# A change to a kernel

A Trainium2 kernel in raw Bass. Each change is traced through the code before it is run; then its result is given, and at the end why.

## The inputs

From the reference program:

~~~python
D_MODEL = 1024
BATCH = 1
SEQ = 1024
DEPTH = 2
N_META = 16
HEAD_DIM = 64
N_HEADS = D_MODEL // HEAD_DIM
N_A_LAYERS = DEPTH // 2
N_B_LAYERS = DEPTH - N_A_LAYERS
DECAY_LORA = 64
ICLR_LORA = 64
VRES_LORA = 32
Q_BLOCK = 128
NORM_EPS = 1e-6
GN_EPS = 64e-5
A_IN_WIDTH = 4 * D_MODEL + DECAY_LORA + ICLR_LORA
kernel_name = "yoco_rwkv7_fox_hybrid"
_drawn_inputs = setup_inputs
def setup_inputs(seed: int = 0) -> dict:
    key = jax.random.key(seed)
    ks = iter(jax.random.split(key, 40))
    D, H, NA, NB = D_MODEL, N_HEADS, N_A_LAYERS, N_B_LAYERS
    def nrm(shape, scale):
        return scale * jax.random.normal(next(ks), shape, jnp.float32)
    def unif(shape):
        return jax.random.uniform(next(ks), shape, jnp.float32, 0.05, 0.95)
    return {
        "x": nrm((BATCH, SEQ, D), 1.0),
        "meta_tokens": nrm((N_META, D), 1.0),
        "a_norm": 1.0 + nrm((NA, D), 0.1),
        "a_w_in": nrm((NA, D, A_IN_WIDTH), D ** -0.5),
        "a_shift_mu": unif((NA, A_IN_WIDTH)),
        "a_vres_down": nrm((NA - 1, D, VRES_LORA), D ** -0.5),
        "a_vres_mu": unif((NA - 1, VRES_LORA)),
        "a_vres_up": nrm((NA - 1, VRES_LORA, D), VRES_LORA ** -0.5),
        "a_vres_bias": 0.5 + nrm((NA - 1, D), 0.1),
        "a_decay_up": nrm((NA, DECAY_LORA, D), 0.5 * DECAY_LORA ** -0.5),
        "a_decay_bias": -0.5 + nrm((NA, D), 0.5),
        "a_iclr_up": nrm((NA, ICLR_LORA, D), ICLR_LORA ** -0.5),
        "a_iclr_bias": nrm((NA, D), 0.1),
        "a_k_k": 0.85 + nrm((NA, D), 0.05),
        "a_k_a": 1.0 + nrm((NA, D), 0.05),
        "a_r_k": nrm((NA, D), 0.1),
        "a_gn_w": 1.0 + nrm((NA, D), 0.1),
        "a_gn_b": nrm((NA, D), 0.02),
        "a_w_out": nrm((NA, D, D), 0.5 * D ** -0.5),
        "kv_norm": 1.0 + nrm((D,), 0.1),
        "kv_w": nrm((D, 2 * D + H), D ** -0.5),
        "kv_f_bias": 3.0 + nrm((H,), 0.5),
        "k_norm": 1.0 + nrm((HEAD_DIM,), 0.1),
        "b_norm": 1.0 + nrm((NB, D), 0.1),
        "b_w_in": nrm((NB, D, 2 * D), D ** -0.5),
        "b_q_norm": 1.0 + nrm((NB, HEAD_DIM), 0.1),
        "b_w_out": nrm((NB, D, D), 0.5 * D ** -0.5),
    }
def setup_inputs(seed=0):
    import zlib
    import numpy as np
    out = dict(_drawn_inputs(seed))
    spreads = {}
    factors = {'meta_tokens': 3.75,
     'a_decay_up': 3.6,
     'a_iclr_bias': 5.31,
     'a_k_k': 8.0,
     'a_k_a': 4.152,
     'a_gn_b': 8.0,
     'kv_norm': 4.775,
     'kv_f_bias': 2.835,
     'k_norm': 8.0,
     'b_norm': 4.862,
     'b_q_norm': 7.581}
    for name, (base, spread) in spreads.items():
        noise = np.random.default_rng([zlib.crc32(name.encode()), seed]).standard_normal(out[name].shape)
        drawn = base * np.exp(spread * noise) if base else spread * noise
        out[name] = __import__('jax').numpy.asarray(drawn.astype(out[name].dtype))
    for name, factor in factors.items():
        out[name] = (out[name] * factor).astype(out[name].dtype)
    return out
~~~

## The kernel

This version passes the check below. Parts that the changes do not touch are left out, as marked.

~~~python
from contextlib import ExitStack
import numpy as np
import concourse.bass as bass
from concourse import mybir
F32 = mybir.dt.float32
F32R = mybir.dt.float32r
BF16 = mybir.dt.bfloat16
ALU = mybir.AluOpType
ACT = mybir.ActivationFunctionType
AX = mybir.AxisListType
P = 128
D = 1024
SEQ = 1024
META = 16
T = SEQ + META
HD = 64
H = D // HD
KO = D // P
SEG = 348
TP = 3 * SEG
CH = 64
NT = 9
OFF = NT * P - T
TW = OFF + TP
LORA = 64
A_COLS = 4 * D + 2 * LORA
RMS_EPS = 1e-6
GN_EPS = 64e-5
KK_FLOOR = 1e-12
C_DECAY = float(np.exp(-0.5)) / 2
LN_SCALE = 2.0 ** 20
MASKED = -1e30
SCALE = HD ** -0.5
(Q_MUR, Q_MUK, Q_MUV, Q_MUZ, Q_DB, Q_IB, Q_KK, Q_KA, Q_RK, Q_GW, Q_GB,
 Q_NR, Q_NK, Q_NV, Q_NZ, Q_HDB, Q_HIB, Q_NKA) = range(18)
NQ = 18
ROW_LORA, ROW_AN, ROW_KVN, ROW_BN, ROW_KN, ROW_QN, NROWS = 88, 89, 97, 105, 113, 114, 115
C_LORA = NQ * KO
C_AN, C_KVN, C_BN, C_KN, C_QN, C_NLORA = (C_LORA + 1, C_LORA + 9, C_LORA + 17, C_LORA + 25,
                                          C_LORA + 26, C_LORA + 27)
NCOLS = C_LORA + 28
# ... lines 42 to 50 left out
        self.w_loaded0 = sem("w_loaded0")
        self.w_loaded1 = sem("w_loaded1")
        self.w_scaled = sem("w_scaled")
        self.w_hi = sem("w_hi")
        self.w_half = sem("w_half")
        self.w_lo = sem("w_lo")
# ... lines 57 to 165 left out
        self.b_done = sem("b_done")
        self.b_evac = sem("b_evac")
        self.hn_sq = sem("hn_sq")
# ... lines 169 to 199 left out
def build(nc, x, meta, rows, w_in, up, w_out, kv_w, f_bias, b_w_in, b_w_out, ident_d, masks_d, levels_d,
          causal_d, out):
    ctx = ExitStack()
    with ctx:
        def sb(name, shape, dt=F32):
            return ctx.enter_context(nc.sbuf_tensor(name, shape, dt))
        S = Signals(lambda name: ctx.enter_context(nc.semaphore(name)))
        X_LOADED = (S.x_loaded0, S.x_loaded1, S.x_loaded2, S.x_loaded3)
        W_LOADED = (S.w_loaded0, S.w_loaded1)
        O_LOADED, FIN_STORED = (S.o_loaded0, S.o_loaded1), (S.fin_stored0, S.fin_stored1)
        XT_LOADED = (S.xt_loaded0, S.xt_loaded1)
        P_DONE, P_MASKED = (S.p_done0, S.p_done1), (S.p_masked0, S.p_masked1)
        X_DONE, X_COPIED = (S.x_done0, S.x_done1), (S.x_copied0, S.x_copied1)
        H_LOADED, C_ROWS = (S.h_loaded0, S.h_loaded1), (S.c_rows0, S.c_rows1)
        xt_scr = nc.dram_tensor("xt_scr", (P, KO * TP), F32, kind="Internal").ap()
        oa_scr = nc.dram_tensor("oa_scr", (KO, P, TP), F32, kind="Internal").ap()
        ob_scr = nc.dram_tensor("ob_scr", (KO, P, SEQ), F32, kind="Internal").ap()
        c_scr = nc.dram_tensor("c_scr", (H, 2, TP), F32, kind="Internal").ap()
# ... lines 218 to 231 left out
        EPS_RMS, EPS_GN, LN_BACK = (cst[:, i:i + 1] for i in range(3))
        xh = sb("xh", [P, KO, TP], F32R)
        xl = sb("xl", [P, KO, TP], F32R)
        wr = sb("wr", [P, 2, KO, P])
        wh = sb("wh", [P, 4, KO, P], F32R)
        wl = sb("wl", [P, 4, KO, P], F32R)
        gp = sb("gp", [P, 2])
        ARENA = 24288
        with nc.sbuf_tensor("arena", [P, ARENA], F32) as arena:
# ... lines 241 to 246 left out
        EXTRA = slice(HD, HD + 3)
        ARENA_B = 13848
        arena_b = sb("arena_b", [P, ARENA_B])
        chi, clo = (a[:, 2:4, :, :].rearrange("p s k c -> p (s k c)")[:, 0:TP] for a in (wh, wl))
        ps = ctx.enter_context(nc.psum_tensor("ps", [P, 8, 512], F32))
        at = [0]
        def carve(n):
            at[0] += n
            assert at[0] <= ARENA, at[0]
            return arena[:, at[0] - n:at[0]]
        def carve_b(n):
            at[0] += n
            assert at[0] <= ARENA_B, at[0]
            return arena_b[:, at[0] - n:at[0]]
# ... lines 261 to 269 left out
        SEG_T = [(0, META + 2 * P)] + [(META + i * P, META + (i + 2) * P) for i in (2, 4, 6)]
        NSEG, SW = len(SEG_T), META + 2 * P
# ... lines 272 to 296 left out
        kb, qb, zb, vb, bsq, brs, zg = (carve_b(TP) for _ in range(7))
# ... lines 298 to 311 left out
        G = [ps[:, 0:3, 0:SEG], ps[:, 3:6, 0:SEG]]
        GO = [ps[:, 1:4, 0:SEG], ps[:, 4:7, 0:SEG]]
        def seg3(a):
            return a.rearrange("p (c t) -> p c t", c=3)
        def param(c, n=1):
            return params[:, c:c + n]
        def q(i):
            return pp[:, i:i + 1]
        def f32(a):
            return a.bitcast(F32)
        TILE_TOK = [META] + [P] * KO
        TILE_AT = [0] + [META + P * i for i in range(KO)]
        STATS = ((0, 4), (4, NT))
        PARTS_X = [(0, 4), (4, 7), (7, NT)]
        PART_T = [(TILE_AT[a], TILE_AT[b - 1] + TILE_TOK[b - 1]) for a, b in PARTS_X]
        N_XN = len(PARTS_X) * KO
        N_XL = N_XN // 2
        tmp_x = [sq2[i // 2][:, (i % 2) * TP // 2:(i % 2 + 1) * TP // 2] for i in range(4)]
        N_A = 1
        N_AO = N_A + 4 * KO
        N_F = N_AO + KO
        N_B = N_F + 1
        N_BO = N_B + 4 * KO
        A_ORDER = [Q_MUK, Q_MUV, Q_MUR, Q_MUZ]
        UNITS = [(qb_, kt) for qb_ in range(2) for kt in range(4 * qb_ + 5)]
        NU = len(UNITS)
        def unit(w):
            qb_, kt = UNITS[w]
            q0 = max(qb_ * 512, kt * P - META)
            n_q = qb_ * 512 + 512 - q0
            off = META + q0 - kt * P
            return min(P, T - kt * P), q0, n_q, off, max(0, min(P - off, n_q))
        KSEG = [(t, i, 512 * i, min(512 * i + 512, META + (t + 1) * P)) for t in range(KO)
                for i in range(-(-(META + (t + 1) * P) // 512))]
        NS = len(KSEG)
        L_VROW1, L_K, L_SK, L_Q, L_SQ, L_V, L_VROW0, L_Z = 0, 2, 5, 8, 11, 14, 17, 19
        NCH = 22
        B_G, B_SM, B_ST, B_PV = (0, 1), (2, 3), (4, 5), (6, 7)
        def chunk(p, local):
            return NCH * p + NCH - 2 + local
        GROUPS = [(0, 1), (2, 3), (4,), (5, 6), (7, 8), (9, 10), (11, 12), (13,)]
        def sumsq_bank(i, n_):
            return B_SM[i] if i < 2 else B_G[n_ % 2]
        M_FIRST = 8
        def proj(j, i, *between):
            return [("proj", j, i, 0), *between, ("proj", j, i, 1)]
        def order(e, more):
            maxima = iter([("smax", 1 - e, i) for i in range(NS)])
            def m(n):
                return [next(maxima) for _ in range(n)]
            fill = [[] for _ in GROUPS]
            if e == 0:
                fill[0] = [("vrow", 1, 0), ("vrow", 1, 1), ("stackk", 1), ("stackq", 1)]
                if more:
                    fill[1] = proj(0, 0)
                    fill[2] = m(2) + proj(0, 1, *m(2))
                    fill[3] = m(2) + proj(0, 2, *m(2))
                    fill[4] = ([("sumsq", 0, i) for i in range(3)] + [("den", 1), ("rsq", 0)] + proj(1, 0, *m(2)) + m(1))
                    fill[5] = [("norm", 0)] + m(2) + proj(1, 1, *m(1))
                    fill[6] = [("maxrow", 1)] + proj(1, 2) + [("gated", 1)]
                    fill[7] = [("gate",)]
                else:
                    fill[1] = [("wsplit",)]
                    fill[2] = m(3)
                    fill[3] = m(3) + [("orow", 0)]
                    fill[4] = m(3) + [("den", 1), ("orow", 1)]
                    fill[5] = m(3) + [("gated", 1), ("orow", 2)]
                    fill[6] = m(2) + [("gate",), ("orow", 3)]
                    fill[7] = [("maxrow", 1)]
            elif more:
                fill[0] = [("sumsq", 1, i) for i in range(3)] + [("den", 0), ("rsq", 1)] + proj(2, 0) + [("stackk", 0)]
                fill[1] = proj(2, 1) + [("norm", 1), ("stackq", 0)]
                fill[2] = proj(2, 2) + [("gated", 0)]
                fill[3] = [("vrow", 0, 0), ("vrow", 0, 1)] + m(2) + proj(3, 0, *m(2))
                fill[4] = m(2) + proj(3, 1, *m(2))
                fill[5] = m(2) + [("proj", 3, 2, 0)] + m(2)
                fill[6] = m(2) + [("wsplit",)]
                fill[7] = [("maxrow", 0), ("proj", 3, 2, 1)]
            else:
                for i in range(3):
                    fill[1 + i] = [("orow", 4 + i)]
                fill[2] = [("den", 0), ("gated", 0)] + fill[2]
            steps = [("scores", e, 0)]
            for g in range(len(GROUPS)):
                steps += fill[g]
                if g + 1 < len(GROUPS):
                    steps += [("scores", e, g + 1)]
                steps += [("weighted", e, g)]
            return steps
        def first_round():
            def of(j):
                return sum([proj(j, i) for i in range(3)], [])
            return (of(0) + [("sumsq", 0, i) for i in range(3)] + [("rsq", 0), ("norm", 0), ("forget",)]
                    + of(1) + [("sumsq", 1, i) for i in range(3)] + [("rsq", 1), ("norm", 1)]
                    + [("stackk", 0)] + proj(2, 0) + proj(2, 1) + [("stackq", 0)] + proj(2, 2)
                    + [("vrow", 0, i) for i in range(2)]
                    + [("smax", 0, i) for i in range(5)] + of(3)
                    + [("smax", 0, i) for i in range(5, NS)] + [("maxrow", 0)])
        LEVELS = 6
        B_SY, B_R, B_P, B_M, B_GA = 0, (1, 2), 3, (4, 5), (6, 7)
        XT_, X_ = 0, 1
# ... lines 413 to 415 left out
        S_COLS, Y_AT, META_AT = slice(0, CH), 4 * CH, 6 * CH
        HALVES = (slice(0, CH), slice(CH, P))
        A_BA, A_BR, A_KA, A_KR = (slice(i * CH, (i + 1) * CH) for i in range(4))
        R_A, R_B, R_K, R_V, R_Q = range(5)
        AFTER_A = 3 * 4 * KO
        def head(e):
            return slice(e * HD, (e + 1) * HD)
        def tiles(s_):
            return [(0, 2 * s_ + 1), (1, 2 * s_ + 2)] + ([(2, 0)] if s_ == 0 else [])
        def blocks(s_):
            return [(2 * j + e, j, e) for j, _ in tiles(s_) for e in range(2)]
        def far(x, c):
            return HALVES[c if x == 0 else 1 - c]
        def p_cols(x, n=1):
            return slice(AT_0 + x * CH, AT_0 + (x + n) * CH)
        def xt_cols(nb, x, n=1):
            return slice(AT_0 + (x - nb) * CH, AT_0 + (x - nb + n) * CH)
        def local_cols(u):
            c0 = (u if u < 3 else 2 - u % 2) * P
            return slice(c0, c0 + P)
        def tiles_before(p, s_):
            return NT * p + (2 * s_ + 1 if s_ else 0)
        def unit_back(p, s_, n):
            return (p, s_ - n) if s_ >= n else (p - 1, s_ - n + NSEG)
        def level(p, s_, l):
            return 3 * (NSEG * p + s_) + l % 3
        PARTS = ((0, 3), (3, 6), (6, KO))
        FRONT_IN = [[("decay",), ("k", 0)],
# ... lines 444 to 450 left out
        FRONT_ONLY = ([("low",)] + FRONT_IN[0] + FRONT_IN[1] + [("first", 2, 0), ("first", 2, 1)] + FRONT_IN[2]
                      + [("first", 3, 0), ("first", 3, 1)] + sum(FRONT_IN[3:6], []) + [("rsqrt",)]
                      + sum(FRONT_IN[6:], []))
        EARLY = [[], [("p", 0)], [("x", 0), ("q",)], [("p", 1)], [("x", 1)], [("p", 2)], [("x", 2)], []]
        LATE = [[("p", 3)], [("x", 3)], [("p", 4)], [("x", 4)], [("p", 5)], [("x", 5)], [("wu",)], [("mm",)]]
        BOTH = [[], [("px", 0, 3)], [("px", 4, 0)], [("px", 1, 4)], [("px", 5, 1)], [("px", 2, 5)], [("wx",)], []]
        CHAIN = [[("chain", 1)], [("chain", 2)], [("chain", 3)], [("y",)], [], [], [], []]
# ... lines 458 to 493 left out
        def last_round_order():
            steps, row = [], 0
            for st_ in round_order(NSEG - 1, True, True, True, False, False):
                steps.append(st_)
                if st_[0] in ("x", "wu"):
                    steps.append(("orow", row))
                    row += 1
            return steps
        def tail_order():
            pieces = [("ao", m, k) for k in range(KO - 1) for m in range(2)]
            steps = []
            for st_ in round_order(1, False, False, True, False, False):
                steps.append(st_)
                if st_[0] in ("chain", "y", "gn1"):
                    steps.append(pieces.pop(0))
            return steps + pieces
        block = ctx.enter_context(nc.Block())
        @block.sync
        def _(sp_):
# ... lines 513 to 518 left out
            for t in range(2, NT, 2):
                if t >= 4:
                    sync.wait_ge(X_LOADED[t % 4], 16 * (t // 4))
                sync.dma_start(xrow[t], x[(t - 1) * P:t * P, :]).then_inc(X_LOADED[t % 4], 16)
            def load_w(n, src, slot, wait):
                if wait is not None:
                    sync.wait_ge(S.w_lo, wait)
                    if not isinstance(wait, int):
                        sync.sem_inc(S.w_asked, 1)
                sync.dma_start(wr[:, slot, :, 0:src.shape[2]], src).then_inc(W_LOADED[slot], 16)
            wi = w_in.rearrange("(k p) n -> p k n", p=P)
            kvw = kv_w.rearrange("(k p) n -> p k n", p=P)
# ... lines 531 to 570 left out
            def load_h(m):
                if m >= 2:
                    sync.wait_ge(S.fin_sum, m - 1)
                sync.dma_start(hres[m % 2], xt_scr[:, m * TP + META:m * TP + T]).then_inc(H_LOADED[m % 2], 16)
# ... lines 575 to 587 left out
        def _(pool):
# ... lines 589 to 600 left out
            for i in range(1, N_XN, 2):
                (t0, t1), k = PART_T[i // KO], i % KO
                pool.wait_ge(S.x_hi, i + 1)
                pool.tensor_tensor(xl[:, k, t0:t1], tmp_x[i % 4][:, 0:t1 - t0], f32(xh[:, k, t0:t1]), ALU.subtract)\
                    .then_inc(S.setup_pool, 1)
            def scale_w(slot, gain, loaded, width=P):
                pool.wait_ge(W_LOADED[slot], loaded)
                pool.tensor_tensor(wr[:, slot, :, 0:width], wr[:, slot, :, 0:width],
                                   param(gain, KO).unsqueeze(2).to_broadcast([P, KO, width]),
                                   ALU.mult).then_inc(S.w_scaled, 1)
            def round_pool(p, s_, steps):
                F, n3 = NSEG * p + s_ + 1, NSEG * p + s_ - 3
# ... lines 613 to 616 left out
                for st_ in steps:
# ... lines 618 to 620 left out
                    if kind == "decay":
                        pool.wait_ge(S.cumlog, F + 1)
                        pool.tensor_tensor(lw[:, 0:n], cum[:, 0:n], lw[:, 0:n], ALU.subtract).then_inc(S.cum_before, 1)
                    elif kind == "kraw":
                        pool.wait_ge(S.k_mix, F + 1)
# ... lines 626 to 639 left out
                    elif kind == "split":
                        j, half = st_[1:]
                        k = slice(4 * half, 4 * half + 4)
                        if half:
                            pool.wait_ge(S.w_hi, 4 * p + 4 + N_A + j + 1)
                        else:
                            pool.wait_ge(S.w_half, 4 * p + 4 + j + 1)
                        lo_ = pool.tensor_tensor(wl[:, j, k, :], wr[:, (N_A + j) % 2, k, :], f32(wh[:, j, k, :]),
                                                 ALU.subtract)
                        if half:
                            lo_.then_inc(S.w_lo, 1)
                    elif kind == "gn3":
                        pair, sg = unit_back(p, s_, 3)
# ... lines 653 to 681 left out
            pool.dma_start(xt_scr, h_t.rearrange("p k t -> p (k t)")).then_inc(S.h_stored, 16)
            def scale_b(q_, j):
                scale_w((N_B + j) % 2, (C_KVN, C_BN)[j % 2], 32 * q_ + 16 * ((N_B + j) // 2 + 1))
            scale_b(0, 0)
# ... lines 686 to 692 left out
            pool.wait_ge(S.x_lo, N_XL + 2 * KO)
            pool.wait_ge(S.w_scaled, 4)
            for e in range(2):
                for a in (kb2[e], qb2[e], qc2[e]):
                    pool.memset(f32(a[EXTRA, :]), 1.0).then_inc(S.setup_bp, 1)
            pool.wait_ge(S.setup_bp, 6)
            for e in range(2):
                pool.memset(f32(qc2[e][HD:HD + 1, :]), 0.0).then_inc(S.setup_bp, 1)
            pool.wait_ge(S.setup_bp, 8)
            pool.wait_ge(S.c_stored, 32)
            pool.sem_inc(S.ob_free, 1)
            def store_ob(p, e):
                pool.wait_ge(S.o_gated, 2 * p + e + 2)
                pool.dma_start(ob_scr[p][head(e), :], ob[head(e), :]).then_inc(S.ob_stored, 16)
                pool.wait_ge(S.ob_stored, 16 * (2 * p + e) + 16)
                pool.sem_inc(S.ob_free, 1)
            scale_b(0, 3)
            scale_b(1, 0)
            for p in range(KO - 1):
                scale_b(p + 1, 1)
                scale_b(p + 1, 2)
                if p:
                    store_ob(p - 1, 1)
                scale_b(p + 1, 3)
                store_ob(p, 0)
                if p + 2 < KO:
                    scale_b(p + 2, 0)
            pool.wait_ge(W_LOADED[N_BO % 2], 16 * (N_BO // 2 + 1))
            pool.wait_ge(S.w_scaled, 1 + 4 * KO)
            pool.sem_inc(S.w_scaled, 1)
            store_ob(KO - 2, 1)
            store_ob(KO - 1, 0)
            store_ob(KO - 1, 1)
        @block.scalar
        def _(act):
            def split_hi(slot, loaded, scaled, hi_free, width=P, slot_hi=None):
                if scaled is None:
                    act.wait_ge(W_LOADED[slot], loaded)
                else:
                    act.wait_ge(S.w_scaled, scaled)
                if hi_free is not None:
                    act.wait_ge(S.proj_done, hi_free + AFTER_A)
                act.activation(wh[:, slot if slot_hi is None else slot_hi, :, 0:width], wr[:, slot, :, 0:width], ACT.Copy).then_inc(S.w_hi, 1)
            def normalise():
                act.wait_ge(S.h_sumsq, len(PARTS_X) + 1)
                act.activation(seg3(rstd), G[0], ACT.Ln, scale=1.0 / D, bias=EPS_RMS).then_inc(S.h_ln, 1)
                act.wait_ge(S.h_ln, 3)
                act.activation(rstd, rstd, ACT.Exp, scale=-0.5).then_inc(S.h_rstd, 1)
                for k in range(KO):
                    act.wait_ge(S.xn_mul, N_XN + k + 1)
                    act.activation(xh[:, k, :], sq2[k % 2], ACT.Copy).then_inc(S.x_hi, 1)
            def split_a(q_, j, half, after):
                act.wait_ge(W_LOADED[(N_A + j) % 2], 32 * q_ + 16 * ((N_A + j) // 2 + 1))
                if after is not None:
                    act.wait_ge(S.proj_done, after)
                k = slice(4 * half, 4 * half + 4)
                act.activation(wh[:, j, k, :], wr[:, (N_A + j) % 2, k, :], ACT.Copy)\
                    .then_inc(S.w_hi if half else S.w_half, 1)
            def load_x(t):
                act.dma_start(xrow[t], x[(t - 1) * P:t * P, :]).then_inc(X_LOADED[t % 4], 16)
# ... lines 753 to 795 left out
            def split_row(r, k):
                act.wait_ge(O_LOADED[k % 2], 16 * (KO // 2 * (r // 2) + k // 2 + 1))
                src = osq[k % 2] if r == 1 else obq[k % 2]
                act.activation(xh[:, k, 0:src.shape[1]], src, ACT.Copy).then_inc(S.x_hi, 1)
            def round_act_a(p, s_, steps):
# ... lines 801 to 809 left out
                def mu(j, name):
                    act.wait_ge(S.proj_done, 4 * F + j + 2)
                    if not begin:
                        act.wait_ge(S.shifted, 4 * F - 4 + j + 2)
                        act.wait_ge(S.mu_done, 4 * F - 4 + j + 2)
                    m = n + 2 if s1 else n
                    act.activation(mut[j][:, 1:m], ps[:, B_GA[(0, 1, 0, 0)[j]], 0:m - 1], ACT.Copy, scale=q(name))\
                        .then_inc(S.mu_done, 1)
                def copy_up(pair):
                    src = upall[:, pair * P:(pair + 1) * P] if isinstance(pair, int) else upall[:, bass.ds(pair * P, P)]
                    act.activation(upf, src, ACT.Copy).then_inc(S.up_copied, 1)
                for st_ in steps:
# ... lines 822 to 862 left out
                    elif kind == "kraw":
# ... lines 864 to 871 left out
                        if not begin:
                            act.wait_ge(S.b_tilde, F)
                        act.activation(sq[:, 0:n], kk[:, 0:n], ACT.Square).then_inc(S.kk_sq, 1)
                    elif kind == "r":
                        mu(2, Q_MUR)
# ... lines 877 to 934 left out
                    elif kind == "gn1":
# ... lines 936 to 938 left out
                        act.wait_ge(S.gn_scaled, i + 1)
                        act.activation(gsq[:, 0:g1 - g0], y_t[:, g0:g1], ACT.Square).then_inc(S.gn_sq, 1)
            act.sem_inc(S.gn_ln, 1)
            act.wait_ge(S.setup_dve, 25)
# ... lines 943 to 961 left out
            for m in range(KO):
# ... lines 963 to 965 left out
                act.wait_ge(S.res_added, m + 1)
                if m >= 3:
                    act.wait_ge(S.h_acc, m - 2)
                act.activation(sq2[m % 2] if m else rstd, h_t[:, m, :], ACT.Square).then_inc(S.h_sq, 1)
            n = N_F
            split_hi(n % 2, None, 1, n - 1, H)
            split_hi((N_B + 0) % 2, None, 2, N_B - 2)
            normalise()
            def split_b(p, j):
                act.wait_ge(S.w_scaled, 4 * p + 6 + j)
                act.wait_ge(S.b_done, NCH * p + (15, 20, 25, 31)[j])
                act.activation(wh[:, (N_B + j) % 2, :, :], wr[:, (N_B + j) % 2, :, :], ACT.Copy).then_inc(S.w_hi, 1)
            def round_act(p, steps, c_next):
                first = p < 0
                for st_ in steps:
                    kind = st_[0]
                    if kind == "wsplit":
                        if p == KO - 1:
                            act.wait_ge(W_LOADED[(N_BO + 1) % 2], 16 * ((N_BO + 1) // 2 + 1))
                            act.wait_ge(S.b_done, NCH * KO - 2)
                            act.activation(wh[:, (N_BO + 1) % 2, :, :], wr[:, (N_BO + 1) % 2, :, :], ACT.Copy)\
                                .then_inc(S.w_hi, 1)
                        else:
                            split_b(p + 1, 0)
                    elif kind == "orow":
                        if st_[1] == 0:
                            act.wait_ge(S.b_done, NCH * KO - 2)
                        split_row(3, st_[1])
                    elif kind == "proj":
# ... lines 995 to 1000 left out
                                split_b(p, j + 1)
                        if half == 0:
                            continue
                        act.wait_ge(S.b_done, n_ + 1)
                        if i == 0 and not first:
                            if j < 2:
                                act.wait_ge(S.stacked, 10 * p + (6, 10)[j])
                            elif j == 3:
                                act.wait_ge(S.bz_gate, p + 1)
                        bank = i if first and j == 0 else B_G[(i + (L_K, L_Q, L_V, L_Z)[j]) % 2]
                        act.activation((kb, qb, vb, zb)[j][:, i * SEG:(i + 1) * SEG], ps[:, bank, 0:SEG],
                                       ACT.Copy).then_inc(S.b_evac, 1)
                        if i == 2 and j < 2:
                            act.wait_ge(S.b_evac, n_ + 1)
                            if j:
                                act.wait_ge(S.b_done, chunk(p, L_SK) + 3)
                            act.activation(bsq, (kb, qb)[j], ACT.Square).then_inc(S.hn_sq, 1)
                    elif kind == "sumsq":
                        j, i = st_[1:]
                        local = (L_SK, L_SQ)[j] + i
                        n_ = chunk(p, local)
                        act.wait_ge(S.b_done, n_ + 1)
                        if i == 0 and not (first and j == 0):
                            act.wait_ge(S.hn_full, 2 * p + 2 + j)
                        act.activation(brs[:, i * SEG:(i + 1) * SEG], ps[:, sumsq_bank(i, local), 0:SEG], ACT.Ln,
                                       scale=1.0 / HD, bias=EPS_RMS).then_inc(S.b_evac, 1)
                    elif kind == "den":
                        n_ = 2 * (p - st_[1]) + st_[1]
                        if n_ >= 0:
                            act.wait_ge(S.pv_read, 2 * n_ + 2)
                            act.activation(den[head(st_[1]), :], den[head(st_[1]), :], ACT.Ln).then_inc(S.d_ln, 1)
                            if ("rsq", 1 - st_[1]) not in steps:
                                act.wait_ge(S.d_ln, n_ + 1)
                                act.activation(den[head(st_[1]), :], den[head(st_[1]), :], ACT.Exp, scale=-1.0)\
                                    .then_inc(S.d_recip, 1)
# ... lines 1036 to 1044 left out
                    elif kind == "rsq":
                        j = st_[1]
                        act.wait_ge(S.b_evac, chunk(p, (L_SK, L_SQ)[j]) + 3)
                        act.activation(brs, brs, ACT.Exp, scale=-0.5).then_inc(S.hn_rstd, 1)
                        n_ = 2 * p - 1 + j
                        if ("den", 1 - j) in steps and n_ >= 0:
                            act.wait_ge(S.d_ln, n_ + 1)
                            act.activation(den[head(1 - j), :], den[head(1 - j), :], ACT.Exp, scale=-1.0)\
                                .then_inc(S.d_recip, 1)
                    elif kind == "stackk":
# ... lines 1055 to 1061 left out
                        act.wait_ge(S.hn_full, 2 * q_ + 1)
                        act.activation(ka[e][d, :], kb[d, :], ACT.Copy).then_inc(S.st_hi, 1)
                    elif kind == "stackq":
                        e = st_[1]
                        q_ = p + 1 - e
                        d = slice(e * HD, (e + 1) * HD)
                        act.wait_ge(S.hn_full, 2 * q_ + 2)
                        act.activation(qa[e][d, :], qb[d, :], ACT.Copy).then_inc(S.st_hi, 1)
                    elif kind == "vrow":
                        e, i = st_[1:]
                        local = (L_VROW0, L_VROW1)[e] + i
                        act.wait_ge(S.b_done, chunk(p, local) + 1)
                        if p + e > 0:
                            act.wait_ge(S.pv_done, NU * (2 * p + 1 - e))
                        c = slice(e * HD, (e + 1) * HD)
                        bank = ps[:, B_G[local % 2], :]
                        if i == 0:
                            act.activation(vflat[e][:, 0:7, c], bank[:, 0:7 * HD].rearrange("p (t c) -> p t c", c=HD),
                                           ACT.Copy).then_inc(S.b_evac, 1)
                        else:
                            act.activation(vflat[e][:, 7, c], bank[:, 0:HD], ACT.Copy)
                            act.activation(vflat[e][0:META, 8, c], bank[0:META, HD:2 * HD], ACT.Copy)\
                                .then_inc(S.b_evac, 1)
                    elif kind == "gate":
                        act.wait_ge(S.o_gated, 2 * p + 1)
                        act.wait_ge(S.b_evac, chunk(p - 1, L_Z) + 3)
                        act.activation(zg, zb, ACT.Tanh, scale=0.5).then_inc(S.bz_tanh, 1)
                    elif kind == "maxrow":
# ... lines 1090 to 1095 left out
                    elif kind == "scores":
                        e, g = st_[1:]
                        for i, w in enumerate(GROUPS[g]):
                            n_k, q0, n_q, _, _ = unit(w)
                            n_ = NU * (2 * p + e) + w
                            act.wait_ge(S.st_done, n_ + 1)
                            if n_ >= 4:
                                act.wait_ge(S.pv_done, n_ - 3)
                            act.activation(pt[n_ % 4][0:n_k, 0:n_q], ps[0:n_k, B_ST[i], 0:n_q], ACT.Exp,
                                           scale=SCALE).then_inc(S.p_exp, 1)
# ... lines 1106 to 1136 left out
        def _(dve):
            def split_lo(slot, n, width=P, raw=None):
                dve.wait_ge(S.w_hi, n + 1)
                dve.tensor_tensor(wl[:, slot, :, 0:width], wr[:, slot if raw is None else raw, :, 0:width],
                                  f32(wh[:, slot, :, 0:width]), ALU.subtract).then_inc(S.w_lo, 1)
            def normalise():
                dve.wait_ge(S.h_rstd, 3)
                def lo(k):
                    dve.wait_ge(S.x_hi, N_XN + KO + k + 1)
                    dve.tensor_tensor(xl[:, k, :], sq2[k % 2], f32(xh[:, k, :]), ALU.subtract).then_inc(S.x_lo, 1)
                for k in range(KO):
                    if k >= 2:
                        lo(k - 2)
                        dve.wait_ge(S.x_lo, N_XL + KO + k - 1)
                    dve.tensor_tensor(sq2[k % 2], h_t[:, k, :], rstd, ALU.mult).then_inc(S.xn_mul, 1)
                lo(KO - 2)
                lo(KO - 1)
            def row_diag(t):
                n = TILE_TOK[t]
                dve.tensor_scalar(diag[t][0:n, 0:n], ident[0:n, 0:n], row_stat[0:n, t:t + 1], None, ALU.mult)\
                    .then_inc(S.x_diag, 1)
            def x_normed(i):
                c, k = i // KO, i % KO
                t0, t1 = PART_T[c]
                dve.wait_ge(S.h_sumsq, c + 1)
                if i >= 4 and i % 2:
                    dve.wait_ge(S.setup_pool, 6 + (i - 4) // 2 + 1)
                elif i >= 4:
                    dve.wait_ge(S.x_lo, (i - 4) // 2 + 1)
                dve.scalar_tensor_tensor(tmp_x[i % 4][:, 0:t1 - t0], h_t[:, k, t0:t1], param(C_AN + k),
                                         ps[:, 4 + c, 0:t1 - t0], ALU.mult, ALU.mult).then_inc(S.xn_mul, 1)
            def x_low(i):
                (t0, t1), k = PART_T[i // KO], i % KO
                dve.wait_ge(S.x_hi, i + 1)
                dve.tensor_tensor(xl[:, k, t0:t1], tmp_x[i % 4][:, 0:t1 - t0], f32(xh[:, k, t0:t1]), ALU.subtract)\
                    .then_inc(S.x_lo, 1)
# ... lines 1173 to 1243 left out
            def split_lo_a(q_, j, half):
                k = slice(4 * half, 4 * half + 4)
                if half:
                    dve.wait_ge(S.w_hi, 4 * q_ + N_A + j + 1)
                else:
                    dve.wait_ge(S.w_half, 4 * q_ + j + 1)
                lo_ = dve.tensor_tensor(wl[:, j, k, :], wr[:, (N_A + j) % 2, k, :], f32(wh[:, j, k, :]), ALU.subtract)
                if half:
                    lo_.then_inc(S.w_lo, 1)
# ... lines 1253 to 1262 left out
            def split_row(r, k):
                dve.wait_ge(S.x_hi, N_XN + KO * (r - 1) + k + 1)
                src = osq[k % 2] if r == 1 else obq[k % 2]
                dve.tensor_tensor(xl[:, k, 0:src.shape[1]], src, f32(xh[:, k, 0:src.shape[1]]), ALU.subtract)\
                    .then_inc(S.x_lo, 1)
# ... lines 1268 to 1278 left out
                def shift(out_, j, keep):
                    dve.wait_ge(S.mu_done, 4 * F + j + 2)
                    c = slice(2, n + 2) if s1 else slice(0, n)
                    dve.scalar_tensor_tensor(out_, ps[:, B_GA[(0, 1, 0, 0)[j]], c], q(keep), mut[j][:, c],
                                             ALU.mult, ALU.add).then_inc(S.shifted, 1)
                def start_pair():
                    dve.tensor_copy(gp[:, :], pp[:, Q_GW:Q_GW + 2]).then_inc(S.gn_params, 1)
# ... lines 1286 to 1358 left out
                        def mask(lo_, hi_):
                            m = masks[:, lo_:hi_].unsqueeze(1).unsqueeze(1).to_broadcast([P, 2, nj, hi_ - lo_])
                            return dve.tensor_tensor(am[:, :, j0:j0 + nj, lo_:hi_], got[:, :, :, lo_:hi_], m, ALU.mult)
# ... lines 1362 to 1478 left out
            dve.tensor_scalar(seg3(f_in[0:H, :]), g[0:H], fb_in[0:H, :], None, ALU.add).then_inc(S.f_logit, 1)
            dve.memset(vflat[0][:, :, HD:], 1.0).then_inc(S.setup_b, 1)
            dve.memset(vflat[1][:, :, 0:HD], 1.0).then_inc(S.setup_b, 1)
            dve.memset(f_b[0:H, :], 1.0).then_inc(S.setup_b, 1)
            dve.memset(mpart, MASKED).then_inc(S.setup_b, 1)
            dve.wait_ge(S.setup_b, 4)
            dve.sem_inc(S.o_gated, 1)
            def round_dve(p, steps):
                for st_ in steps:
                    kind = st_[0]
                    if kind == "wsplit":
                        if p == KO - 1:
                            split_lo((N_BO + 1) % 2, N_BO + 1)
                        else:
                            split_lo(N_B % 2, 4 * p + 8 + N_B)
                    elif kind == "orow":
                        split_row(3, st_[1])
                    elif kind == "proj":
                        j, i, half = st_[1:]
                        if i == 0 and j < 3 and half == 0:
                            split_lo((N_B + j + 1) % 2, 4 * p + 4 + N_B + j + 1)
                    elif kind == "forget":
                        dve.wait_ge(S.f_logit, 1)
                        dve.wait_ge(S.f_abs, 1)
                        dve.tensor_scalar(f_in[0:H, :], f_in[0:H, :], 0.0, None, ALU.min).then_inc(S.f_min, 1)
                        dve.wait_ge(S.f_min, 1)
                        dve.wait_ge(S.f_ln, 1)
                        dve.tensor_tensor(f_in[0:H, :], f_in[0:H, :], f_a[0:H, :], ALU.subtract).then_inc(S.f_log, 1)
                        dve.wait_ge(S.f_log, 1)
                        dve.wait_ge(S.setup_b, 3)
                        dve.tensor_tensor_scan(f_a[0:H, :], f_b[0:H, :], f_in[0:H, :], 0.0, ALU.mult, ALU.add).then_inc(S.f_cum, 1)
                        dve.wait_ge(S.f_cum, 1)
                        dve.tensor_scalar(f_b[0:H, :], f_a[0:H, :], -1.0 / SCALE, None, ALU.mult).then_inc(S.c_scaled, 1)
                        dve.wait_ge(S.c_hi, 1)
                        dve.tensor_tensor(clo[0:H, :], f_b[0:H, :], f32(chi[0:H, :]), ALU.subtract).then_inc(S.c_lo, 1)
                        dve.wait_ge(S.c_lo, 1)
                    elif kind == "norm":
# ... lines 1516 to 1519 left out
                    elif kind == "stackk":
# ... lines 1521 to 1523 left out
                        dve.wait_ge(S.st_hi, 4 * q_ + 2 * e + 1)
                        dve.tensor_tensor(ka[e][o, :], kb[d, :], f32(ka[e][d, :]), ALU.subtract).then_inc(S.stacked, 1)
                        dve.tensor_copy(kb2[e][0:HD, :], f32(ka[e][d, :])).then_inc(S.stacked, 1)
                    elif kind == "stackq":
# ... lines 1528 to 1560 left out
                    elif kind == "gated":
                        b, q_ = head(st_[1]), p - st_[1]
                        n_ = 2 * q_ + st_[1]
                        if n_ >= 0:
                            dve.wait_ge(S.d_recip, n_ + 1)
                            dve.wait_ge(S.pv_free, 2 * n_ + 2)
                            dve.scalar_tensor_tensor(ob[b, :], ob[b, :], 0.5, den[b, :], ALU.mult, ALU.mult)\
                                .then_inc(S.o_scaled, 1)
                            dve.wait_ge(S.o_scaled, n_ + 1)
                            dve.wait_ge(S.bz_gate, q_ + 1)
                            dve.tensor_tensor(ob[b, :], ob[b, :], zg[b, META:T], ALU.mult).then_inc(S.o_gated, 1)
# ... lines 1572 to 1578 left out
            for m in range(KO):
                dve.wait_ge(S.proj_done, AFTER_A + N_B + m + 1)
                dve.wait_ge(H_LOADED[m % 2], 16 * (m // 2 + 1))
                if m >= 2:
# ... lines 1583 to 1589 left out
        def _(pe):
            def products(group, slot, width=P, segs=3, seg=SEG, channels=range(KO)):
                for c in range(segs):
                    acc = group[0:width, c, 0:seg]
                    t = slice(c * seg, (c + 1) * seg)
                    for k in channels:
                        pe.matmul(acc, wh[:, slot, k, 0:width], xh[:, k, t], start=(k == 0), stop=False)
                        pe.matmul(acc, wl[:, slot, k, 0:width], xh[:, k, t], start=False, stop=False)
                        mm = pe.matmul(acc, wh[:, slot, k, 0:width], xl[:, k, t], start=False, stop=(k == KO - 1))
                return mm
            def over(group, lhs, src):
                for c in range(3):
                    mm = pe.matmul(group[:, c, :], lhs, src[:, c * SEG:(c + 1) * SEG], start=True, stop=True)
                return mm
            pe.wait_ge(S.consts_loaded, 96)
            pe.transpose(ps[:, 7, 0:NROWS], prow[0:NROWS, :], ident[0:NROWS, 0:NROWS]).then_inc(S.param_tr, 1)
            def spread(c):
                a, b = PARTS_X[c]
                pe.wait_ge(S.x_diag, 4 if c == 0 else NT)
                for t in range(a, b):
                    n, t0 = TILE_TOK[t], TILE_AT[t] - TILE_AT[a]
                    mm = pe.matmul(ps[:, 4 + c, t0:t0 + n], all_ones[0:n, :], diag[t][0:n, 0:n], start=True, stop=True,
                                   skip_group_check=True)
                mm.then_inc(S.h_sumsq, 1)
# ... lines 1614 to 1626 left out
            spread(2)
            pe.wait_ge(S.w_lo, 2)
            pe.wait_ge(S.x_evac, NT + 2)
            pe.wait_ge(S.setup_pool, 6)
# ... lines 1631 to 1641 left out
            def round_pe_a(p, s_, steps):
# ... lines 1643 to 1655 left out
                def product(j, bank, part):
                    if part == 0:
                        pe.wait_ge(S.w_lo, 4 * q_ + N_A + j + 2)
                    t = slice(t0 - 2 if s1 else t0, t1)
                    for k in range(*PARTS[part]):
                        pe.matmul(bank, wh[:, j, k, :], xh[:, k, t], start=(k == 0), stop=False)
                        pe.matmul(bank, wl[:, j, k, :], xh[:, k, t], start=False, stop=False)
                        mm = pe.matmul(bank, wh[:, j, k, :], xl[:, k, t], start=False, stop=(k == KO - 1))
                    if part == 2:
                        mm.then_inc(S.proj_done, 1)
# ... lines 1666 to 1682 left out
                def x_ready(l):
                    h = l // 3
                    pu, su = (early, late)[h]
                    pe.wait_ge(P_MASKED[h], level(pu, su, l) + 1)
                    if l == 1:
                        pe.wait_ge(X_COPIED[0], level(pu, su, 0) + 1)
                    if l == 3 and has_early:
                        pe.wait_ge(S.ar_masked, 5 * p + s_ + 2)
                    elif l > 3 and has_early:
                        pe.wait_ge(X_COPIED[0], level(*early, l - 4) + 1)
                    elif h == 0 and has_late:
                        pe.wait_ge(X_COPIED[1], level(*late, l) + 1)
                def wu_ready():
                    pe.wait_ge(X_COPIED[1], level(*late, LEVELS - 1) + 1)
                    pe.wait_ge(S.q_copied, n1 + 1)
                    if has_early:
                        pe.wait_ge(P_MASKED[0], level(*early, 2) + 1)
                def p_seed(nb):
                    pe.matmul(ps[:, B_P, 0:nb * CH], identb[:, :],
                              identc[:, :].unsqueeze(1).to_broadcast([P, nb, CH]), start=True, stop=False,
                              skip_group_check=True)
                def p_block(l, block):
                    x, j, e = block
                    pu, su = (early, late)[l // 3]
                    for c, hc in enumerate(HALVES):
                        to = p_banks[far(x, c), p_cols(x)] if l else ps[hc, B_P, x * CH:(x + 1) * CH]
                        mm = pe.matmul(to, am2[su % 2][hc, e, j, A_BA], xs2[su % 2][hc, X_, x, :] if l else ident[hc, hc],
                                       start=(l > 0), stop=True, skip_group_check=True)
                    return mm
# ... lines 1712 to 1724 left out
                def x_block(l, block):
                    x, h = block[0], l // 3
                    su = (early, late)[h][1]
                    for c, hc in enumerate(HALVES):
                        r = far(x, c)
                        mm = pe.matmul(x_banks[hc, p_cols(x)], xs2[su % 2][r, XT_, x, :], pm2[h][r, x, :], start=True,
                                       stop=True, skip_group_check=True)
                    return mm
                def q_block(block):
                    x, j, e = block
                    for hc in HALVES:
                        mm = pe.matmul(ps[hc, B_R[0], x * CH:(x + 1) * CH], am[hc, e, j, A_KA],
                                       rows_sb[hc, j, R_V, head(e)], start=True, stop=True, skip_group_check=True)
                    return mm
# ... lines 1739 to 2171 left out
            def back(m):
                pe.wait_ge(S.fin_sum, m + 1)
                if m >= 2:
                    pe.wait_ge(S.fin_evac, m - 1)
                for t in range(KO):
                    mm = pe.transpose(ps[:, 4 + 2 * (m % 2) + t // 4, (t % 4) * P:(t % 4 + 1) * P],
                                      fin[m % 2][:, t * P:(t + 1) * P], ident[:, :])
                mm.then_inc(S.fin_tr, 1)
            def bank_pair(m):
                return ps[:, 2 * (m % 2):2 * (m % 2) + 2, :]
# ... lines 2182 to 2195 left out
def kernel(**inputs):
# ... lines 2197 to 2199 left out
    rows = np.concatenate(
# ... lines 2201 to 2203 left out
        + [a["a_shift_mu"][0][4 * D:].reshape(1, P), a["a_norm"][0].reshape(-1, P),
           a["kv_norm"].reshape(-1, P), a["b_norm"][0].reshape(-1, P),
           np.tile(a["k_norm"], 2)[None], np.tile(a["b_q_norm"][0], 2)[None]], axis=0)
# ... lines 2207 to 2209 left out
    masks = np.tile(np.concatenate([strict, upto, strict, upto], axis=1), (2, 1)).astype(np.float32)
# ... lines 2211 to 2214 left out
    levels = np.concatenate([np.tile(m[:CH, :CH], (2, 1)) for m in lev], axis=1).astype(np.float32)
# ... lines 2216 to 2227 left out
    for name, v in arrays.items():
        v = np.ascontiguousarray(v)
        feeds[f"in_{name}"] = v
        aps[name] = nc.dram_tensor(f"in_{name}", v.shape, mybir.dt.from_np(v.dtype), kind="ExternalInput").ap()
    aps["out"] = nc.dram_tensor("out_0", (SEQ, D), F32, kind="ExternalOutput").ap()
# ... lines 2233 to 2236 left out
~~~

## The check

Each version is built for the chip and then run in the instruction-level simulator with its race detector on. The run must end, and the outputs must be finite and agree with the reference within bounds. A version can fail by a data race, a semaphore race, a deadlock, NaN or inf, wrong values, a read of memory that it has not written, or a refusal by the build. The simulator fills memory that was never written with NaN and refuses most reads of bytes that still belong to an earlier tile. The race detector takes semaphore waits and drains, with what follows from them, as order. Queue order serves between TensorE's matmuls and transposes, except in the row-tile case below; on another engine it does not order a compute instruction's write after an earlier compute instruction's read, whatever the distance. It also counts as data races, when nothing orders them, two engines on one PSUM bank and 32-partition quadrant, reads included; two matmuls from different row tiles of one tiling mode into one bank and quadrant; and two Pool instructions in which different Q7 cores both read or both write the same 16 partitions, the cores being counted from each operand's start partition. A wait on an engine's compute instruction covers its earlier compute instructions. Most reads of SBUF or PSUM bytes last written under another tensor's name are refused, padding included.

## Change 1, to the kernel above

~~~diff
--- before.py
+++ after.py
@@ -367,9 +367,9 @@
                     fill[2] = m(2) + proj(0, 1, *m(2))
                     fill[3] = m(2) + proj(0, 2, *m(2))
                     fill[4] = ([("sumsq", 0, i) for i in range(3)] + [("den", 1), ("rsq", 0)] + proj(1, 0, *m(2)) + m(1))
-                    fill[5] = [("norm", 0)] + m(2) + proj(1, 1, *m(1))
+                    fill[5] = m(2) + proj(1, 1, *m(1)) + [("norm", 0)]
                     fill[6] = [("maxrow", 1)] + proj(1, 2) + [("gated", 1)]
-                    fill[7] = [("gate",)]
+                    fill[7] = [("square",), ("gate",)]
                 else:
                     fill[1] = [("wsplit",)]
                     fill[2] = m(3)
@@ -381,9 +381,9 @@
             elif more:
                 fill[0] = [("sumsq", 1, i) for i in range(3)] + [("den", 0), ("rsq", 1)] + proj(2, 0) + [("stackk", 0)]
                 fill[1] = proj(2, 1) + [("norm", 1), ("stackq", 0)]
-                fill[2] = proj(2, 2) + [("gated", 0)]
+                fill[2] = proj(2, 2)
                 fill[3] = [("vrow", 0, 0), ("vrow", 0, 1)] + m(2) + proj(3, 0, *m(2))
-                fill[4] = m(2) + proj(3, 1, *m(2))
+                fill[4] = m(2) + proj(3, 1, *m(2)) + [("gated", 0)]
                 fill[5] = m(2) + [("proj", 3, 2, 0)] + m(2)
                 fill[6] = m(2) + [("wsplit",)]
                 fill[7] = [("maxrow", 0), ("proj", 3, 2, 1)]
@@ -706,20 +706,33 @@
                 pool.dma_start(ob_scr[p][head(e), :], ob[head(e), :]).then_inc(S.ob_stored, 16)
                 pool.wait_ge(S.ob_stored, 16 * (2 * p + e) + 16)
                 pool.sem_inc(S.ob_free, 1)
+            def low_b(n):
+                slot = n % 2
+                pool.wait_ge(S.w_hi, n + 1)
+                pool.tensor_tensor(wl[:, slot, :, :], wr[:, slot, :, :], f32(wh[:, slot, :, :]), ALU.subtract)\
+                    .then_inc(S.w_lo, 1)
             scale_b(0, 3)
             scale_b(1, 0)
             for p in range(KO - 1):
+                n = N_B + 4 * (p + 1)
                 scale_b(p + 1, 1)
                 scale_b(p + 1, 2)
+                if p == 0:
+                    pool.wait_ge(S.w_lo, n + 2)
+                low_b(n + 1)
+                scale_b(p + 1, 3)
+                low_b(n + 2)
                 if p:
                     store_ob(p - 1, 1)
-                scale_b(p + 1, 3)
-                store_ob(p, 0)
                 if p + 2 < KO:
                     scale_b(p + 2, 0)
-            pool.wait_ge(W_LOADED[N_BO % 2], 16 * (N_BO // 2 + 1))
-            pool.wait_ge(S.w_scaled, 1 + 4 * KO)
-            pool.sem_inc(S.w_scaled, 1)
+                else:
+                    pool.wait_ge(W_LOADED[N_BO % 2], 16 * (N_BO // 2 + 1))
+                    pool.wait_ge(S.w_scaled, 1 + 4 * KO)
+                    pool.sem_inc(S.w_scaled, 1)
+                low_b(n + 3)
+                store_ob(p, 0)
+                low_b(n + 4)
             store_ob(KO - 2, 1)
             store_ob(KO - 1, 0)
             store_ob(KO - 1, 1)
@@ -975,6 +988,11 @@
                 act.wait_ge(S.w_scaled, 4 * p + 6 + j)
                 act.wait_ge(S.b_done, NCH * p + (15, 20, 25, 31)[j])
                 act.activation(wh[:, (N_B + j) % 2, :, :], wr[:, (N_B + j) % 2, :, :], ACT.Copy).then_inc(S.w_hi, 1)
+            def square(p, j):
+                act.wait_ge(S.b_evac, chunk(p, (L_K, L_Q)[j]) + 3)
+                if j:
+                    act.wait_ge(S.b_done, chunk(p, L_SK) + 3)
+                act.activation(bsq, (kb, qb)[j], ACT.Square).then_inc(S.hn_sq, 1)
             def round_act(p, steps, c_next):
                 first = p < 0
                 for st_ in steps:
@@ -1010,11 +1028,10 @@
                         bank = i if first and j == 0 else B_G[(i + (L_K, L_Q, L_V, L_Z)[j]) % 2]
                         act.activation((kb, qb, vb, zb)[j][:, i * SEG:(i + 1) * SEG], ps[:, bank, 0:SEG],
                                        ACT.Copy).then_inc(S.b_evac, 1)
-                        if i == 2 and j < 2:
-                            act.wait_ge(S.b_evac, n_ + 1)
-                            if j:
-                                act.wait_ge(S.b_done, chunk(p, L_SK) + 3)
-                            act.activation(bsq, (kb, qb)[j], ACT.Square).then_inc(S.hn_sq, 1)
+                        if i == 2 and (j == 0 or j == 1 and first):
+                            square(p, j)
+                    elif kind == "square":
+                        square(p, 1)
                     elif kind == "sumsq":
                         j, i = st_[1:]
                         local = (L_SK, L_SQ)[j] + i
@@ -1489,13 +1506,11 @@
                     if kind == "wsplit":
                         if p == KO - 1:
                             split_lo((N_BO + 1) % 2, N_BO + 1)
-                        else:
-                            split_lo(N_B % 2, 4 * p + 8 + N_B)
                     elif kind == "orow":
                         split_row(3, st_[1])
                     elif kind == "proj":
                         j, i, half = st_[1:]
-                        if i == 0 and j < 3 and half == 0:
+                        if p < 0 and i == 0 and j < 3 and half == 0:
                             split_lo((N_B + j + 1) % 2, 4 * p + 4 + N_B + j + 1)
                     elif kind == "forget":
                         dve.wait_ge(S.f_logit, 1)
~~~

### Trace

1. The diff, hunk by hunk.
 - `order(0, True)`: `("norm", 0)` goes behind `proj(1, 1)`. `fill[7]` gains `("square",)` before `("gate",)`. Touches kb, brs, bsq, hn_sq, hn_full.
 - `order(1, True)`: `("gated", 0)` goes from `fill[2]` to `fill[4]`. Touches ob, den, zg, o_gated.
 - Pool: new `low_b(n)` writes wl[n % 2] from wr and wh, waits w_hi, and increments w_lo. The order of scale_b and store_ob changes, and p == 0 gains a wait on w_lo.
 - ACT: `square(p, j)` takes the Square of qb out of proj for p >= 0.
 - DVE: the `else` of wsplit is removed, and the proj split is limited to p < 0.

2. Numbers. N_A = 1, N_AO = 33, N_F = 41, N_B = 42, N_BO = 42 + 32 = 74. Weight n uses slot n % 2. PE waits `4 * q_ + N_A + j + 2` on w_lo for weight 4q + N_A + j, while w_hi for the same weight is index + 1. So w_lo stands at n + 2 once weight n is split. The new `pool.wait_ge(S.w_lo, n + 2)` at p = 0, n = 46, asks for 48, meaning weight 46 is split.

3. Which weights does each engine split? The old DVE did 4p + 4 + 42 + j + 1: for p = -1 weights 43, 44, 45; for p = 0 weights 47, 48, 49. Its wsplit did 4p + 50: p = 0 gives 50, p = 6 gives 74. The new Pool loop gives n + 1..n + 4: p = 0 gives 47..50, p = 3 gives 59..62, p = 6 gives 71..74. Every weight that the two removed DVE branches handled for p >= 0 is covered once. Weight 75 stays with DVE, `split_lo((N_BO + 1) % 2, N_BO + 1)`.

4. Who splits weight 46? `first_round()` holds no wsplit, and DVE's printed proj branch stops at 45. The split must therefore sit in the unprinted DVE lines after round_dve. Whether it goes through the removed branch at p = -1 cannot be seen. The new wait for 48 presumes that it remains, and no finding is built on it.

5. Can the Pool order lock up? p = 0: scale 47 needs its load after low 45, and scale 48 needs its load after low 46, both before the new wait. low 47 needs ACT's w_hi 48, from split_b(0, 1). scale 49 (slot 1) needs low 47, which is earlier in the queue. low 48 needs split_b(0, 2), with b_done 25, the end of projection 0. scale 50 needs low 48. low 49 is before store_ob(0, 0), so PE can run proj 3 in `fill[3]` ahead of `gated 0` in `fill[4]`. low 50 needs ACT's wsplit in `fill[6]`. At p = 3, `store_ob(2, 1)` needs o_gated 7, produced by `("gated", 1)` in order 0 and free of weight 61. The printed order contains no cycle.

6. Are the operands of low_b safe? They are SBUF only, all 128 partitions, so each Q7 core stays on its own 16. The w_hi increment follows ACT's read of the scaled wr. ACT's b_done thresholds 20, 25, 31 and 15 place the last product of the slot's former weight before the copy, so the write of wl follows PE's reads. Reloading wr goes through w_lo.

7. The moved Square. `square(p, 1)` waits b_evac chunk(p, 8) + 3, which is the last qb evacuation, and b_done chunk(p, 5) + 3, which is the last read of bsq by the k sums. The q sums come in the next order's `fill[0]`. `norm 0` still precedes the second use of brs, since ACT's sumsq for j = 1 waits `S.hn_full, 2 * p + 3`. The body of norm and PE's treatment of the new kind are left out; the visible orders agree.

8. The moved `gated 0`. It waits d_recip, pv_free and bz_gate. Projection 3 in `fill[3]` writes zb, not zg, and the next gate waits `o_gated, 2 * p + 1`. Head 0's store follows the gating. This closes.

9. The two-engine count of w_lo. At the start, Pool's wait for 48 puts DVE's increments before Pool's first. What orders the return from Pool to DVE? Pool's last is low_b(74), issued after `store_ob(6, 0)`; its increment should make w_lo 76. DVE's is split_lo for 75 in order(0, False), `fill[1]`, p = 7; its increment should make 77. DVE waits only `S.w_hi` >= 76.

10. Does w_hi 76 imply Pool's low_b(74)? ACT issues it after W_LOADED[1] >= 16 * 38 and `b_done` >= 22 * 8 - 2 = 174. The 174th chunk is chunk(6, 21) = 173, projection 3 of the last pair, made with weight 73. Weight 74 is not part of it. The load of 75 reuses slot 1, which weight 73's split frees at w_lo 75, one short of 76. ACT's w_hi 75 precedes low_b(74), but nothing comes back from it.

11. Can another Pool signal close the gap? `store_ob(6, 0)` releases ob_free before low_b(74), so it says nothing about it. The next release, `store_ob(6, 1)`, waits o_gated 6 * 2 + 1 + 2 = 15, from `("gated", 1)` in `fill[5]` of p = 7, later in DVE's own queue than `fill[1]`. w_scaled for 74 is raised before low_b(73). No printed path leads from low_b(74) to DVE's increment.

12. Consequence. w_lo stands at 75 with two unordered increments pending. A wait for 76, which guards the reload of wr slot 0 with weight 76, can be met by DVE's increment for 75 while Pool has not read wr or written wl for 74. That wait is in an unprinted sync line, but load_w waits on w_lo in general, and slot 0 must be reloaded for output weight 76. Previously both increments came from DVE in queue order. Even if Pool is usually first in time, since it starts around round 6's end, the detector counts order rather than timing.

13. Forecast. The certain fault is the missing return handover on w_lo between Pool's weight 74 and DVE's weight 75, a semaphore race. The data race on wr or wl slot 0 is its consequence. A deadlock through weight 46 remains possible only through unseen lines. The rest of the moves close.

Verdict before the run: it fails with a semaphore race (chance of passing: 12 in 100).

### Result

The version failed with a data race.

~~~text
RaceCondition: Single-core race (core 0)
WRITE(wr) without proper synchronization with prior op READ(wr) which is Pool instruction #357, but this WRITE is only synchronized with Pool instructions through #355. The current op is SDMA packets on HWDGE queue of SP (qSPDynamicHW) engines 0,1,2,3,4,5,6,7,8,9,10,11,12,13,14,15 (#113 on engine 0).
Prior Instruction I-1235 :  PL TensorTensor wait:S[w_hi]>=75 out=[dt.float32r@wl_set:[[4096, 128], [1, 1024]]] in=[dt.float32@wr_set:[[2048, 128], [1, 1024]], dt.float32@wh_set:[[4096, 128], [1, 1024]]] op=AluOpType.subtract  update:S[w_lo]++1
Current Instruction I-235 :  SP DMACopy wait:S[w_lo]>=76 out=[dt.float32@wr_set:[[2048, 128], [128, 8], [1, 128]]] in=[dt.float32@in_b_w_out_set+256:[[1024, 128], [131072, 8], [1, 128]]] queue=qSPDynamicHW mode=Copy oob_is_err=True cce_op=AluOpType.bypass single_packet=False ant_dge_precooked=True  update:S[w_loaded0]+=16
~~~

## Trying a fix

Step 12 found this: Pool #357, waiting w_hi 75, is `low_b(74)`; the SP copy at offset 256 is weight 76 behind w_lo 76; DVE's weight 75 supplied that count. DVE must wait for w_lo `N_BO + 2` = 76 before its split, leaving Pool's order intact.

~~~diff
--- before.py
+++ after.py
@@ -1506,4 +1506,5 @@
                     if kind == "wsplit":
                         if p == KO - 1:
+                            dve.wait_ge(S.w_lo, N_BO + 2)
                             split_lo((N_BO + 1) % 2, N_BO + 1)
                     elif kind == "orow":
~~~

With the wait, Pool's increment makes 76 and DVE's makes 77, so the SP copy's wait includes Pool's read of `wr`. No cycle shows: `low_b(74)` needs `o_gated` 14 and ACT's `w_hi` 75, both produced in round 6, ahead of DVE's round 7. Weight 46 evidently got split, since the run came this far. The remaining risk is a fault in round 7 or in unprinted output lines. Chance of passing: 88 in 100.

The patched version passed the check.

The run confirms that the missing handover was the fault, and that weight 46 and the added wait do not lock up; the patched version was not run on a chip. The calls that set the order of the rounds, on which the absence of a cycle rests, are in left-out lines; the run bears it out. This cures it. Given up is overlap: the Vector engine's split of weight 75, and its queue behind it, now wait for `low_b(74)`, itself behind `store_ob(6, 0)`. "DVE's weight 75 supplied that count" is inferred: the message names no increment. The moves of `norm`, `gated` and the Square passed only together.

## Why change 1 failed

The deciding rule is that a wait for a count orders only what the increments it counted imply; a further increment is safe when it is ordered after that wait or after the counted increments. Here neither held. The added wait makes the Vector increment follow the counted ones.

Before the change the Vector engine split both weights, 74 and 75, so one in-order queue kept the two increments apart. The Trainium skill's page "Trainium Architecture — The Big Picture" says that engines run in parallel and synchronise only through semaphores. A chip could therefore form `wl` for weight 74 from overwritten bytes; not run.

The trace in hindsight. The forecast named the wrong kind of failure, though steps 9 to 12 reached the fault and their argument for the missing handover holds. Step 13 went wrong in ranking "a semaphore race" first; that the data race on `wr` slot 0 is "its consequence" is no error, and that race is what the run reported. It assumed, unchecked, that the checker reports the ambiguous count before the unprotected access. Nothing printed fixes that order.

Step 12 already had the pair: `load_w` waits on `w_lo` and then writes `wr`, which `low_b` reads. That access pair is a data race by itself and deserved at least equal rank.

Step 12's aside that Pool is "usually first in time" rested on no timing and is not shown by the run.

Step 4 left weight 46 open. The run got as far as weight 76's load and the patched version ran to its end, so that suspicion is closed, and step 13's possible deadlock with it.

To carry over. When a change moves some increments of a counting semaphore to another engine, check every handover in both directions, the last one included. Where an increment is ordered neither after the wait nor after the increments that the wait counted, name the buffer access that the ambiguous wait releases, since that pair may be reported instead of the semaphore.
